# A change to a kernel

A Trainium2 kernel in raw Bass. Each change is traced through the code before it is run; then its result is given, and at the end why.

## The inputs

From the reference program:

~~~python
D_MODEL = 1024
BATCH = 1
SEQ = 512
DEPTH = 2
CHUNK = 64
Q_BLOCK = 128
EPS = 1e-6
MLA_HEADS = 6
MLA_Q_RANK = 256
MLA_KV_RANK = 128
MLA_NOPE = 64
MLA_ROPE = 32
MLA_V = 64
ROPE_THETA = 10000.0
DIFF_HEADS = 6
DIFF_QK = 32
DIFF_V = 2 * DIFF_QK
CH_HEADS = 4
CH_HD = 64
CH_LEFT = 8
CH_BAND = (CH_LEFT + 1) * CHUNK
REL_MAX = 256
N_REL = REL_MAX + CHUNK
MLA_WIDTH = MLA_HEADS * MLA_V
DIFF_WIDTH = DIFF_HEADS * DIFF_V
CH_WIDTH = CH_HEADS * CH_HD
MIX_WIDTH = MLA_WIDTH + DIFF_WIDTH + CH_WIDTH
IN_MLA = MLA_Q_RANK + MLA_KV_RANK + MLA_ROPE
IN_DIFF = 2 * DIFF_HEADS * 2 * DIFF_QK + DIFF_HEADS * DIFF_V
IN_CH = 3 * CH_WIDTH
IN_WIDTH = IN_MLA + IN_DIFF + IN_CH
D_FF = 2816
CONV_W = 3
DEPTH_2 = 1
N_HEADS_ATTN = 8
HEAD_DIM = 64
D_ATTN = N_HEADS_ATTN * HEAD_DIM
D_SSM = D_MODEL // 2
SSM_GROUP = 16
N_SSM_GROUPS = D_SSM // SSM_GROUP
SSM_STATE = 64
DT_MIN = 1e-3
DT_MAX = 1e-1
N_EXPERT_GROUPS = 4
EXPERTS_PER_GROUP = 8
TOP_K = 2
D_EXPERT = D_MODEL // 4
def setup_inputs(seed=0):
    out = dict(first_inputs(seed))
    for name, value in second_inputs(seed + 1).items():
        if name != "x":
            out[name + "_2"] = value
    return out
def setup_inputs(seed=0):
    import zlib
    import numpy as np
    out = dict(_drawn_inputs(seed))
    spreads = {}
    factors = {'mla_q_norm': 3.001,
     'mla_kv_norm': 2.957,
     'diff_norm': 3.172,
     'mla_out_norm': 2.887,
     'chunk_out_norm': 4.49,
     'norm_mix_g_2': 2.827,
     'q_norm_g_2': 7.855,
     'k_norm_g_2': 5.667,
     'ssm_A_re_2': 64.0,
     'ssm_B_im_2': 2.765,
     'ssm_C_re_2': 2.673,
     'b_router_group_2': 29.057,
     'b_router_expert_2': 8.0,
     'ssm_C_im_2': 2.835,
     'norm_ffn_g_2': 3.905}
    for name, (base, spread) in spreads.items():
        noise = np.random.default_rng([zlib.crc32(name.encode()), seed]).standard_normal(out[name].shape)
        drawn = base * np.exp(spread * noise) if base else spread * noise
        out[name] = __import__('jax').numpy.asarray(drawn.astype(out[name].dtype))
    for name, factor in factors.items():
        out[name] = (out[name] * factor).astype(out[name].dtype)
    return out
~~~

## The kernel

This version passes the check below. Parts that the changes do not touch are left out, as marked.

~~~python
import math
from contextlib import ExitStack
import concourse.bass as bass
from concourse import mybir
F32 = mybir.dt.float32
F32R = mybir.dt.float32r
I32 = mybir.dt.int32
ALU = mybir.AluOpType
ACT = mybir.ActivationFunctionType
AX_X = mybir.AxisListType.X
P = 128
T = 512
D = 1024
KD = D // P
# ... lines 15 to 28 left out
SLOT = 2 * KD * P
RING = 3
# ... lines 31 to 61 left out
for _name, _n in (("ident", P), ("ones", P), ("block64", P), ("inv_freq", 1), ("phase", 1), ("sign", 1), ("eps", 1),
# ... lines 63 to 81 left out
PBUF = 10
# ... lines 83 to 88 left out
    order = []
# ... lines 90 to 140 left out
SSM = D // 2
# ... lines 142 to 145 left out
NE = EG * EPG
DE = D // 4
NR = EG + NE
BIG = 1e30
U32 = mybir.dt.uint32
HROWS = FD + 2
ROWS = P // 2
STEPS = NE // 2
MAX_MORE = T * 2 // (ROWS + 1)
LISTS = 32
assert STEPS + MAX_MORE <= LISTS
EXPERT_SLOTS = 5
EXPERT_WORDS = KD * 2 * DE + 2 * D
# ... lines 159 to 176 left out
    order = []
# ... lines 178 to 231 left out
def build(nc, a, out):
    with ExitStack() as ctx:
        def sb(name, shape, dt=F32):
            return ctx.enter_context(nc.sbuf_tensor(name, shape, dt))
        def sem(name):
            return ctx.enter_context(nc.semaphore(name))
# ... lines 238 to 244 left out
        ring = [sb(f"ring{s}", [P, SLOT]) for s in range(RING)]
# ... lines 246 to 282 left out
        vt = part(NQ * VCOLS).rearrange("p (c v) -> p c v", c=NQ)
        assert used[0] == H_HIGH_AT * T
        pt = [part(NQ * T).rearrange("p (c t) -> p c t", c=NQ) for _ in range(2)]
        sq3 = vm.rearrange("p c v -> p (c v)").rearrange("p (c t) -> p c t", c=3)
        rope_tmp = [pos_i.bitcast(F32), rstd[:, 0, :]]
        osq = work[:, 0:KD * T].rearrange("p (c t) -> p c t", c=KD)
        act_ff = work[:, 0:JF * T].rearrange("p (c t) -> p c t", c=JF)
        conv = [work[:, (JF + n) * T:(JF + n + 1) * T] for n in range(4)]
        sil = [work[:, (JF + 4 + n) * T:(JF + 5 + n) * T] for n in range(2)]
        orst = [work[:, (KD + n) * T:(KD + n + 1) * T] for n in range(5)]
        powers = [work[:, (41 + n) * T:(42 + n) * T] for n in range(2)]
        power_tmp = [work[:, 43 * T:43 * T + T // 2], work[:, 43 * T + T // 2:44 * T]]
        s5 = sb("s5", [P, 20, ST])
        s5r, s5cr, s5ci, s5nci, s5ang, s5sc, s5a, s5b, s5den, s5t = (
            s5[:, 0, :], s5[:, 1, :], s5[:, 2, :], s5[:, 3, :], s5[:, 4:6, :], s5[:, 6:8, :], s5[:, 8:10, :],
            s5[:, 10:12, :], s5[:, 12, :], s5[:, 13:15, :])
        vpow = sb("vpow", [P, 9, 2, ST])
        cmix = [sb(f"cmix{n}", [P, 4, P]) for n in range(2)]
        act_high = [act_high_first[:, n, :] for n in range(EARLY)] + [h_high[:, n, :] for n in range(KD)]
        act_high += [h_low[:, n, :] for n in range(KD)] + [act_high_last[:]]
        act_part = [work[:, (JF + 6 + n) * T:(JF + 7 + n) * T] for n in range(EARLY)] + [h_part[:, n, :] for n in range(KD)]
        act_part += [h[:, n, :] for n in range(KD)] + [conv[0]]
        used[0] = 0
        qa = part(FH * T).rearrange("p (h t) -> p h t", h=FH)
        ka = part(FH * T).rearrange("p (h t) -> p h t", h=FH)
        va = part(NQ * FH * FD).rearrange("p (c v) -> p c v", c=NQ)
        us = part(YT * T).rearrange("p (c t) -> p c t", c=YT)
        ys = part(YT * T).rearrange("p (c t) -> p c t", c=YT)
        gates = part(2 * KD * T).rearrange("p (c t) -> p c t", c=2 * KD)
        wtab = [extra[:, 2 * n * T:2 * (n + 1) * T].rearrange("p (c t) -> p c t", c=2) for n in range(2)]
        zs = [extra[:, (4 + 2 * n) * T:(6 + 2 * n) * T].rearrange("p (c t) -> p c t", c=2) for n in range(2)]
        cs = [extra[:, (8 + 4 * n) * T:(12 + 4 * n) * T].rearrange("p (c t) -> p c t", c=4) for n in range(2)]
        fg = [extra[:, n * T:(n + 1) * T] for n in range(5)]
        y5 = [rstd[:, 0, :], rstd[:, 1, :]]
# ... lines 317 to 323 stand in the diff
        rows_at = experts[:, 0:2 * NQ * D].rearrange("p (c d) -> p c d", c=2 * NQ)
        result = experts[:, 2 * NQ * D:3 * NQ * D].rearrange("p (c d) -> p c d", c=NQ)
        chosen = work[:, 44 * T - 2 * NQ * (P + LISTS):]
        rt = sb("rt", [P, 9, NQ, NE])
        rs = sb("rs", [P, 24, NQ])
        logits = sb("logits", [P, NQ, NR])
        where_i = sb("where_i", [P, 3, 2 * NQ], I32)
        where_f = sb("where_f", [P, 2, 2 * NQ])
        pad = sb("pad", [P, LISTS])
        gather_list = sb("gather_list", [P, LISTS], I32)
        scatter_list = sb("scatter_list", [P, LISTS], I32)
        gather_now = sb("gather_now", [P, 1], I32)
        scatter_now = sb("scatter_now", [P, 1], I32)
        ends = sb("ends", [P, 6, NE])
        ends_i = sb("ends_i", [P, 3, NE], I32)
        block_f = sb("block_f", [P, 2])
        more_i = sb("more_i", [1, 2, LISTS], I32)
        steps_i = sb("steps_i", [1, 1], I32)
        powers_d = nc.dram_tensor("powers_d", [ST, P, 2 * T], F32, kind="Internal").ap()
        hrows_d = nc.dram_tensor("hrows_d", [T + 1, D], F32, kind="Internal").ap()
        yrows_d = nc.dram_tensor("yrows_d", [2 * T + 1, D], F32, kind="Internal").ap()
        bank = [ctx.enter_context(nc.psum_tensor(f"bank{b}", [P, T], F32)) for b in range(8)]
        def c(name, n=None):
            lo, hi = CON[name]
            return con[:, lo:hi] if n is None else con[:, lo + n:lo + n + 1]
        def c2(name, n=None):
            lo, hi = CON2[name]
            return con2[:, lo:hi] if n is None else con2[:, lo + n:lo + n + 1]
        def g(name, n):
            lo = PAR[name][0]
            return par[:, lo + n:lo + n + 1]
        pe_done = sem("pe_done")
        x_in = sem("x_in")
# ... lines 357 to 421 left out
        v_out = sem("v_out")
        g_out = sem("g_out")
        z_ready = sem("z_ready")
        z_step = sem("z_step")
        rotated = sem("rotated")
        cmix_step = sem("cmix_step")
        cmixed = sem("cmixed")
        y_step = sem("y_step")
        y_sig = sem("y_sig")
        gelued = sem("gelued")
        glu_sig = sem("glu_sig")
        glued = sem("glued")
        ssm_mixed = sem("ssm_mixed")
        maxed2 = sem("maxed2")
        exped2 = sem("exped2")
        inv2 = sem("inv2")
        scaled2 = sem("scaled2")
        turned2 = sem("turned2")
        head_out2 = sem("head_out2")
        mix_step = sem("mix_step")
        mixed = sem("mixed")
        x_added2 = sem("x_added2")
        r_step = sem("r_step")
        r_exp = sem("r_exp")
        ranked = sem("ranked")
        chosen_at = sem("chosen_at")
        block_expert = sem("block_expert")
        turned_out = sem("turned_out")
        hrows_out = sem("hrows_out")
        spare_zero = sem("spare_zero")
        expert_in = [sem(f"expert_in{n}") for n in range(EXPERT_SLOTS)]
        expert_down_in = [sem(f"expert_down_in{n}") for n in range(EXPERT_SLOTS)]
        more_in = sem("more_in")
# ... lines 455 to 461 stand in the diff
        silu2 = sem("silu2")
        hidden = sem("hidden")
        h_turn_done = sem("h_turn_done")
        h_turned = sem("h_turned")
        down_done = sem("down_done")
        y_evac = sem("y_evac")
        y_out = [sem(f"y_out{n}") for n in range(2)]
        y_more = sem("y_more")
        list_copied = sem("list_copied")
        list_ready = sem("list_ready")
        planned = sem("planned")
        rows_in = [sem(f"rows_in{n}") for n in range(NQ)]
        x_back = sem("x_back")
        comb_step = sem("comb_step")
        final_out = sem("final_out")
        block = ctx.enter_context(nc.Block())
        @block.sync
        def _(sp):
            sp.dma_start(con[:], a["con"]).then_inc(con_in, 16)
            sp.dma_start(con2[:], a["con2"]).then_inc(con_in, 16)
            sp.dma_start(pos_i[:], a["pos"].to_broadcast([P, T])).then_inc(pos_in, 16)
            sp.dma_start(posc_i[:], a["posc"]).then_inc(pos_in, 16)
            sp.dma_start(x[:], a["x"]).then_inc(x_in, 16)
            def load(l, n, src):
                if n >= RING:
                    sp.wait_ge(pe_done, done(l, *last_use(n - RING)))
                else:
                    sp.wait_ge(pe_done, done(l, *last_use(n - RING + LAYER_BLOCKS)) - PER_LAYER)
                sp.dma_start(ring[n % RING][:, 0:block_words(n)], src).then_inc(arrived[n % RING], 16)
            for l in range(LAYERS):
                sp.wait_ge(layer_end, l + 1)
                sp.dma_start(par[:], a["par"][l]).then_inc(par_in, 16)
                sp.dma_start(rel[:], a["rel"][l]).then_inc(par_in, 16)
# ... lines 495 to 505 left out
                with sp.Fori(1, JF // RING) as r:
                    for s in range(RING):
                        sp.wait_ge(pe_done, r * (2 * RING) + (done(l, "ffn_in", s, 1) - 2 * RING))
                        slot = (BLOCK_FFN_IN + s) % RING
                        sp.dma_start(ring[slot][:], a["w_ffn_in"][l * JF + r * RING + s]).then_inc(arrived[slot], 16)
# ... lines 511 to 514 left out
            def load2(n, src):
# ... lines 516 to 519 left out
                sp.dma_start(ring[n % RING][:], src).then_inc(arrived[n % RING], 16)
# ... lines 521 to 534 left out
                    else:
                        sp.wait_ge(qk_norm, 8)
                        sp.wait_ge(cum_in, 32)
                    sp.dma_start(wtab[st % 2], powers_d[st].rearrange("p (c t) -> p c t", c=2))\
                      .then_inc(powers_in[st % 2], 16)
            sp.wait_ge(cmixed, ST)
            for n in range(B2_GLU, B2_MOE):
                load2(n, a["w2_rest"][n - B2_GLU])
            def load_expert(e):
                slot = e % EXPERT_SLOTS
                at = slot * EXPERT_WORDS
                sp.dma_start(experts[:, at:at + KD * 2 * DE], a["experts"][e, :, 0:KD * 2 * DE]).then_inc(expert_in[slot], 16)
                sp.dma_start(experts[:, at + KD * 2 * DE:at + EXPERT_WORDS], a["experts"][e, :, KD * 2 * DE:])\
                  .then_inc(expert_down_in[slot], 16)
            sp.wait_ge(pe_done, done2("w_out2", KD - 1))
            for e in range(EARLY_EXPERTS, EXPERT_SLOTS):
                load_expert(e)
            for e in range(EXPERT_SLOTS, NE):
                sp.wait_ge(down_done, 2 * ((e - EXPERT_SLOTS) // 2 + 1))
                load_expert(e)
            sp.wait_ge(planned, 1)
            more = sp.value_load(steps_i[0:1, 0:1], min_val=0, max_val=MAX_MORE - 1) + 1
            sp.sem_inc(more_in, 16)
            sp.sem_inc(more_down_in, 16)
            with sp.Fori(0, more) as i:
                e = sp.value_load(more_i[0:1, 0, bass.ds(i, 1)], min_val=0, max_val=NE - 1)
                at = sp.value_load(more_i[0:1, 1, bass.ds(i, 1)], min_val=0, max_val=(EXPERT_SLOTS - 1) * EXPERT_WORDS)
                sp.wait_ge(down_done, i * 2 + 2 * (STEPS - 2))
                sp.sem_inc(more_free, 1)
                sp.wait_ge(more_in, i * 16 + 16)
                sp.sem_inc(more_free, 1)
                sp.dma_start(experts[:, bass.ds(at, KD * 2 * DE)], a["experts"][e, :, 0:KD * 2 * DE]).then_inc(more_in, 16)
                sp.wait_ge(more_down_in, i * 16 + 16)
                sp.sem_inc(more_free, 1)
# ... lines 569 to 576 stand in the diff
            for tc in range(NQ):
                sp.wait_ge(final_out, 2 * (tc + 1))
                sp.dma_start(out[tc * P:(tc + 1) * P, :], result[:, tc, :]).then_inc(stored, 16)
            sp.wait_ge(stored, NQ * 16)
        @block.tensor
        def _(pe):
            order = []
            def finish(ins, *name):
                order.append(name)
                return ins.then_inc(pe_done, 1)
            def weights(l, n):
                pe.wait_ge(arrived[n % RING], l * (LAYER_BLOCKS // RING * 16) + 16 * (n // RING + 1))
                return ring[n % RING]
            def norm_sum(i, dst, *name):
                for k in range(KD):
                    pe.wait_ge(squares, i * KD + (k + 1))
                    ins = pe.matmul(dst[:], c("ones"), h[:, k, :], start=k == 0, stop=k == KD - 1)
                if name:
                    finish(ins, *name)
                else:
                    ins.then_inc(pe_done, 1)
            pe.sem_inc(pe_done, PER_LAYER)
            pe.wait_ge(con_in, 32)
            for l in range(LAYERS):
                norm_sum(l * 2, bank[7], "norm", 0)
                def three(dst, high, low, at, k):
                    pe.matmul(dst, high[:, at], h_high[:, k, :], start=k == 0, stop=False)
                    pe.matmul(dst, high[:, at], h_low[:, k, :], start=False, stop=False)
                    return pe.matmul(dst, low[:, at], h_high[:, k, :], start=False, stop=k == KD - 1)
                def first_two(i, n0, slot, names, b0=0):
                    pe.wait_ge(w_split, l * SPLITS + (n0 + 1))
                    for k in range(KD):
                        pe.wait_ge(h_split, l * (3 * KD) + (i * KD + k + 1))
# ... lines 610 to 629 left out
                for b in range(TOKEN_BLOCKS):
# ... lines 631 to 633 left out
                    for tc in range(NQ):
# ... lines 635 to 640 left out
                        for k in range(KD):
                            at = slice(k * nw, (k + 1) * nw)
                            dst = bank[t % 4][:, 0:nw]
                            pe.matmul(dst, h_high[:, k, tok], w_high[n % 2][:, at], start=k == 0, stop=False)
                            pe.matmul(dst, h_low[:, k, tok], w_high[n % 2][:, at], start=False, stop=False)
                            ins = pe.matmul(dst, h_high[:, k, tok], w_low[n % RING][:, at], start=False, stop=k == KD - 1)
# ... lines 647 to 668 left out
                for step, n in attention_order():
                    if step == "scores":
# ... lines 671 to 678 left out
                        elif n == 0:
# ... lines 680 to 682 left out
                        if kind == "mla":
                            kq = NOPE + ROPE
                            pe.matmul(s[:, 0:nk], qm[0:kq, hd, i * P:(i + 1) * P], km[0:kq, hd, 0:nk], start=True, stop=False)
                            ins = pe.matmul(s[:, i * P:nk], c("ident"), c("mask"), start=False, stop=True)
                        elif kind == "diff":
# ... lines 688 to 695 left out
                    elif step == "turn":
# ... lines 697 to 703 left out
                        for kc in range(i + 1):
                            ins = pe.transpose(bank[3 + n % 2][:, kc * P:(kc + 1) * P],
                                               probs[:, maps[0] % PBUF, kc * P:(kc + 1) * P], c("ident"))
                        finish(ins, "turn", n)
                    else:
# ... lines 709 to 714 left out
                        for kc in range(NQ):
                            if kind == "mla":
                                v = vm[:, kc, hd * MLA_V:(hd + 1) * MLA_V]
                            elif kind == "diff":
# ... lines 719 to 741 left out
                def ffn_in(slot, j, jj, used_up):
                    par_ = jj % 2
                    pe.wait_ge(w_split, j + (l * SPLITS + (SPLIT_FFN + 1)))
                    for s in range(2):
# ... lines 746 to 749 left out
                        if isinstance(j, int):
# ... lines 751 to 756 left out
                with pe.Fori(1, JF // BODY) as r:
# ... lines 758 to 763 left out
                for m in range(KD):
                    if m >= 2:
                        pe.wait_ge(x_added, l * (2 * KD) + (KD + m - 1))
                    for b, name in enumerate(("ffn_half", "ffn_out")):
                        pe.wait_ge(w_split, l * SPLITS + (SPLIT_OUT + 2 * m + b + 1))
                        low = w_low[(BLOCK_FFN_OUT + 2 * m + b) % RING]
                        for k in range(JF // 2):
# ... lines 771 to 774 left out
                            dst = bank[4 + m % 2][:]
                            pe.matmul(dst, w_high[b][:, at], act_high[kk], start=kk == 0, stop=False)
                            pe.matmul(dst, w_high[b][:, at], act_low[:, kk, :], start=False, stop=False)
                            ins = pe.matmul(dst, low[:, at], act_high[kk], start=False, stop=kk == JF - 1)
# ... lines 779 to 783 left out
            def weights2(n):
                pe.wait_ge(arrived[n % RING], RING0 + 16 * (n // RING + 1))
                return ring[n % RING]
# ... lines 787 to 815 left out
            for b in range(2):
                w = weights2(B2_V + b)
                for tc in range(NQ):
                    if b:
                        pe.wait_ge(v_out, tc + 1)
                    elif tc == 0:
# ... lines 822 to 826 left out
            for st in range(ST + 1):
                if st < ST:
# ... lines 829 to 832 left out
                    elif st == 0:
# ... lines 834 to 841 left out
                    elif st == 0:
# ... lines 843 to 877 left out
            for step, n in attention2_order():
                if step == "scores2":
# ... lines 880 to 884 left out
                    elif n == 0:
# ... lines 886 to 889 left out
                    finish(pe.matmul(s[:, i * P:nk], c("ident"), c2("causal"), start=False, stop=True), "scores2", n)
                elif step == "turn2":
# ... lines 892 to 895 left out
                    for kc in range(i + 1):
                        ins = pe.transpose(bank[3 + n % 2][:, kc * P:(kc + 1) * P], probs2[:, n % PBUF2, kc * P:(kc + 1) * P], c("ident"))
# ... lines 898 to 927 left out
            norm_sum(2 * LAYERS + 2, bank[7], "norm2", 2)
            for k in range(KD):
                pe.wait_ge(normed, (2 * LAYERS + 2) * KD + k + 1)
                for tc in range(NQ):
                    ins = pe.matmul(bank[tc][:, 0:NR], h[:, k, tc * P:(tc + 1) * P],
                                    con2[:, CON2["w_router"][0] + k * NR:CON2["w_router"][0] + (k + 1) * NR],
                                    start=k == 0, stop=k == KD - 1)
                    if k == KD - 1:
                        finish(ins, "router", tc)
            for n in range(2 * NQ):
                if n >= 4:
                    pe.wait_ge(turned_out, n - 3)
                for k in range(4):
                    f = 4 * (n % 2) + k
                    ins = pe.transpose(bank[4 + n % 4][:, k * P:(k + 1) * P], h[:, f, n // 2 * P:(n // 2 + 1) * P], c("ident"))
                finish(ins, "ht", n)
            pe.wait_ge(ranked, 1)
            for j in range(NQ):
                ins = pe.matmul(bank[0][:, 0:NE], c("ones"), rt[:, 4, j, :], start=j == 0, stop=j == NQ - 1)
            finish(ins, "count", 0)
            for tc in range(NQ):
                for j in range(tc + 1):
                    ins = pe.matmul(bank[1][:, tc * NE:(tc + 1) * NE], c("ones") if j < tc else c2("before"), rt[:, 4, j, :],
                                    start=j == 0, stop=j == tc)
                finish(ins, "rank", tc)
            pe.wait_ge(chosen_at, 2)
            for n in range(2 * NQ):
                ins = pe.matmul(bank[2][:, 0:LISTS], chosen[:, n * P:(n + 1) * P],
                                chosen[:, 2 * NQ * P + n * LISTS:2 * NQ * P + (n + 1) * LISTS],
                                start=n == 0, stop=n == 2 * NQ - 1)
            finish(ins, "lists", 0)
            pe.wait_ge(block_expert, 1)
            finish(pe.matmul(bank[3][0:1, 0:LISTS], block_f[:, 0:1], con[:, CON["ident"][0]:CON["ident"][0] + LISTS],
# ... lines 961 to 972 stand in the diff
                if not (isinstance(p, int) and p == 0):
                    pe.wait_ge(hidden, p)
                if at is None:
                    for e in (2 * p, 2 * p + 1):
                        pe.wait_ge(expert_in[e % EXPERT_SLOTS], 16 * (e // EXPERT_SLOTS + 1))
                else:
                    pe.wait_ge(more_in, p * 16 - 16 * (STEPS - 2))
                    pe.wait_ge(planned, 1)
                for k in range(KD):
                    if at is None:
                        for s in range(2):
                            o = (2 * p + s) % EXPERT_SLOTS * EXPERT_WORDS + k * 2 * DE
                            ins = pe.matmul(bank[2][s * ROWS:(s + 1) * ROWS, :], xgt[:, k * P + s * ROWS:k * P + (s + 1) * ROWS],
                                            experts[:, o:o + 2 * DE], start=k == 0, stop=k == KD - 1)
                    else:
                        ins = pe.matmul(bank[2][:], xgt[:, k * P:(k + 1) * P], experts[:, bass.ds(at + k * 2 * DE, 2 * DE)],
                                        start=k == 0, stop=k == KD - 1)
                ins.then_inc(gated, 1)
            def h_turn(p):
                pe.wait_ge(hidden, p + 1)
                for k in range(2):
                    ins = pe.transpose(bank[4][:, k * P:(k + 1) * P], hh[:, 1, k * P:(k + 1) * P], c("ident"))
                ins.then_inc(h_turn_done, 1)
            def down(p, at=None):
                pe.wait_ge(h_turned, p + 1)
                if not (isinstance(p, int) and p == 0):
                    pe.wait_ge(y_evac, p * 2)
                if at is None:
                    for e in (2 * p, 2 * p + 1):
                        pe.wait_ge(expert_down_in[e % EXPERT_SLOTS], 16 * (e // EXPERT_SLOTS + 1))
                else:
                    pe.wait_ge(more_down_in, p * 16 - 16 * (STEPS - 2))
                    pe.wait_ge(planned, 1)
                for hf in range(2):
                    for k in range(2):
                        w = KD * 2 * DE + k * D + hf * T
                        if at is None:
                            for s in range(2):
                                o = (2 * p + s) % EXPERT_SLOTS * EXPERT_WORDS + w
                                ins = pe.matmul(bank[5 + hf][s * ROWS:(s + 1) * ROWS, :], hgt[:, k * P + s * ROWS:k * P + (s + 1) * ROWS],
                                                experts[:, o:o + T], start=k == 0, stop=k == 1)
                        else:
                            ins = pe.matmul(bank[5 + hf][:], hgt[:, k * P:(k + 1) * P], experts[:, bass.ds(at + w, T)],
# ... lines 1016 to 1018 left out
            for p in range(STEPS):
# ... lines 1020 to 1024 left out
            more = pe.value_load(steps_i[0:1, 0:1], min_val=0, max_val=MAX_MORE - 1) + 1
            def slot_of(i):
                return pe.value_load(more_i[0:1, 1, bass.ds(i, 1)], min_val=0, max_val=(EXPERT_SLOTS - 1) * EXPERT_WORDS)
            with pe.Fori(0, more - 1) as i:
                at = slot_of(i)
                gate_up(i + STEPS, at)
                x_turn(i + (STEPS + 1))
                h_turn(i + STEPS)
                down(i + STEPS, at)
            last = more + (STEPS - 1)
            at = slot_of(more - 1)
# ... lines 1036 to 1038 left out
            for tc in range(NQ):
                for hf in range(2):
                    if tc == NQ - 1:
                        pe.wait_ge(y_evac, more * 2 + 2 * STEPS)
                    elif tc == 1:
                        pe.wait_ge(hidden, more + STEPS)
                    elif tc == 2:
                        pe.wait_ge(h_turned, more + STEPS)
                    for k in range(4):
                        ins = pe.transpose(bank[BACK[2 * tc + hf]][:, k * P:(k + 1) * P], x[:, 4 * hf + k, tc * P:(tc + 1) * P], c("ident"))
                    ins.then_inc(x_back, 1)
        @block.gpsimd
        def _(pool):
# ... lines 1052 to 1075 left out
            def power_table(st):
                def step(ins):
                    pool.drain()
                step(pool.memset(powers[0][:, 0:1], 1.0))
                step(pool.memset(powers[1][:, 0:1], 0.0))
                for k in range(9):
                    w = 2 ** k
                    vr = vpow[:, k, 0, bass.ds(st, 1)].to_broadcast([P, w])
                    vi = vpow[:, k, 1, bass.ds(st, 1)].to_broadcast([P, w])
                    re, im = powers[0][:, 0:w], powers[1][:, 0:w]
                    t0, t1 = power_tmp[0][:, 0:w], power_tmp[1][:, 0:w]
                    step(pool.tensor_tensor(t0, re, vr, ALU.mult))
                    step(pool.tensor_tensor(t1, im, vi, ALU.mult))
                    step(pool.tensor_tensor(powers[0][:, w:2 * w], t0, t1, ALU.subtract))
                    step(pool.tensor_tensor(t0, re, vi, ALU.mult))
                    step(pool.tensor_tensor(t1, im, vr, ALU.mult))
                    step(pool.tensor_tensor(powers[1][:, w:2 * w], t0, t1, ALU.add))
                pool.dma_start(powers_d[st], work[:, 41 * T:43 * T]).then_inc(powers_out, 16)
                pool.drain()
            for l in range(LAYERS):
                for t in range(NPB):
                    scale_probs(l, t)
                with pool.Fori(l * (ST // LAYERS), (l + 1) * (ST // LAYERS)) as st:
                    power_table(st)
            pool.wait_ge(f_step, 10)
            pool.dma_start(qa[FD:FD + 1, :, :], fg[3][0:FH, :]).then_inc(cum_in, 16)
            pool.dma_start(ka[FD + 1:FD + 2, :, :], fg[4][0:FH, :]).then_inc(cum_in, 16)
            for st in range(ST):
                pool.wait_ge(z_ready, 2 * (st + 1))
                pool.wait_ge(powers_in[st % 2], 16 * (st // 2 + 1))
                if st >= 2:
                    pool.wait_ge(pe_done, done2("C", st - 2))
                w, z, o = wtab[st % 2], zs[st % 2], cs[st % 2]
                pool.tensor_tensor(o[:, 0, :], w[:, 0, :], z[:, 0, :], ALU.mult)
                pool.tensor_tensor(o[:, 1, :], w[:, 1, :], z[:, 1, :], ALU.mult)
# ... lines 1111 to 1125 stand in the diff
            def copy_list(dst, src, count):
                pool.tensor_copy(dst, src).then_inc(list_copied, 1)
                pool.wait_ge(list_copied, count)
# ... lines 1129 to 1152 stand in the diff
                act.activation(rstd[:, 0, :], bank[7][:], ACT.Ln, scale=1.0 / D, bias=c("eps")).then_inc(logs, 1)
                act.wait_ge(logs, i + 1)
                act.activation(rstd[:, 1, :], rstd[:, 0, :], ACT.Exp, scale=-0.5).then_inc(rstd_ready, 1)
            act.wait_ge(con_in, 32)
            act.activation(s5[:, 15, :], c2("log_dt"), ACT.Exp).then_inc(s5_act, 1)
            act.wait_ge(s5_step, 2)
            act.activation(s5r, s5a[:, 0, :], ACT.Exp).then_inc(s5_act, 1)
            act.wait_ge(s5_step, S5_ANGLE)
            act.activation(s5sc, s5ang, ACT.Sin).then_inc(s5_act, 1)
            act.wait_ge(trig_angle, 12)
            act.activation(trig[:], tmp[0][:], ACT.Sin).then_inc(trig_sin, 1)
            act.wait_ge(x_in, 16)
            act.preload_act_table_set("natural_log_exp_and_others")
            for l in range(LAYERS):
                for k in range(KD):
                    if k == 0:
                        act.wait_ge(layer_end, l + 1)
                    act.activation(h[:, k, :], x[:, k, :], ACT.Square).then_inc(squares, 1)
                def split_high(n, par_, words=SLOT):
                    act.wait_ge(w_lowered, n + (l * SPLITS + 1))
                    act.activation(w_high[par_][:, 0:words], w_part[par_][:, 0:words], ACT.Copy).then_inc(w_split, 1)
                split_high(0, 0)
                act.wait_ge(pe_done, done(l, "norm", 0))
                root(l * 2)
                act.wait_ge(lam_step, l * 5 + 2)
                act.activation(lam[:, 2:4], lam[:, 0:2], ACT.Exp).then_inc(lam_exp, 1)
                split_high(1, 1)
                for k in range(KD):
                    act.wait_ge(h_lowered, l * (3 * KD) + (k + 1))
                    act.activation(h_high[:, k, :], h_part[:, k, :], ACT.Copy).then_inc(h_split, 1)
                for t in range(14):
                    act.wait_ge(pe_done, done(l, "feature", t))
                    if t < 3:
                        act.activation(cqkv[:, t, :], bank[t % 4][:], ACT.Copy).then_inc(feature_out, 1)
                    elif t == 3:
# ... lines 1188 to 1192 left out
                    else:
                        scale = 1.0 if 7 <= t < 10 or t >= 12 else (c("diff_q", t - 4) if t < 7 else CH_SCALE)
                        dst = {4: 0, 5: 1, 6: 2, 7: 3, 8: 4, 9: 5, 10: 6, 11: 7, 12: 8, 13: 9}[t]
                        act.activation(qk[:, dst, :], bank[t % 4][:], ACT.Copy, scale=scale).then_inc(feature_out, 1)
# ... lines 1197 to 1271 left out
                def conv_g(tap, s, j):
                    lo = PAR["conv_w"][0] + tap * 2 * JF + s * JF
                    if isinstance(j, int):
                        return par[:, lo + j:lo + j + 1]
                    return par[:, bass.ds(j + lo, 1)]
# ... lines 1277 to 1284 left out
                with act.Fori(1, JF // 2 - 1) as r:
# ... lines 1286 to 1392 left out
            def act_x_turn(p):
                for hf in range(2):
                    act.wait_ge(x_turn_done, p * 2 + (hf + 1))
                    if not (isinstance(p, int) and p == 0):
                        act.wait_ge(gated, p)
                    act.activation(xgt[:, hf * T:(hf + 1) * T], bank[hf][:], ACT.Copy).then_inc(x_turned, 1)
# ... lines 1399 to 1402 left out
            for p in range(STEPS):
# ... lines 1404 to 1406 left out
            more = act.value_load(steps_i[0:1, 0:1], min_val=0, max_val=MAX_MORE - 1) + 1
            with act.Fori(STEPS, more + (STEPS - 1)) as p:
                act_silu(p)
                act_x_turn(p + 1)
            act_silu(more + (STEPS - 1))
        @block.vector
        def _(dve):
# ... lines 1414 to 1418 left out
            def normalise(i, dst, gain):
                dve.wait_ge(rstd_ready, i + 1)
                for k in range(KD):
                    dve.scalar_tensor_tensor(dst[:, k, :], x[:, k, :], gain(k), rstd[:, 1, :], ALU.mult, ALU.mult)\
# ... lines 1423 to 1489 left out
            for l in range(LAYERS):
# ... lines 1491 to 1497 left out
                def mask_and_lower(slot, par_, words, count):
                    dve.tensor_scalar(w_part[par_][:, 0:words].bitcast(I32), ring[slot][:, 0:words].bitcast(I32), HIGH_BITS,
                                      None, ALU.bitwise_and).then_inc(w_masked, 1)
                    dve.wait_ge(w_masked, count)
                    dve.tensor_tensor(w_low[slot][:, 0:words], ring[slot][:, 0:words], w_part[par_][:, 0:words],
# ... lines 1503 to 1533 left out
                def rope(src, dst, scale, n):
# ... lines 1535 to 1541 left out
                    return dve.tensor_tensor(dst, rope_tmp[0][64:96, :], rope_tmp[1][64:96, :], ALU.add)
# ... lines 1543 to 1587 left out
                for u, (kind, hd, m, i) in enumerate(MAPS):
# ... lines 1589 to 1591 left out
                    if kind != "mla":
                        dst = probs[:, u % PBUF, 0:nk]
# ... lines 1594 to 1597 left out
                        dve.tensor_tensor_reduce(dst, near, s, unit, 3.0e38, ALU.add, ALU.min, stat[:, 0, u:u + 1])\
# ... lines 1599 to 1633 left out
                def split(j, jj):
                    n = BLOCK_FFN_IN + jj
                    dve.wait_ge(arrived[n % RING], l * (LAYER_BLOCKS // RING * 16)
                                + (0 if isinstance(j, int) else r * (BODY // RING * 16)) + 16 * (n // RING + 1))
# ... lines 1638 to 1641 left out
                def conv_g(tap, s, j):
                    lo = PAR["conv_w"][0] + tap * 2 * JF + s * JF
                    return par[:, lo + j:lo + j + 1] if isinstance(j, int) else par[:, bass.ds(j + lo, 1)]
                def conv_rest(j, jj):
# ... lines 1646 to 1658 left out
                    hidden_j = act_ff[:, j:j + 1, :] if isinstance(j, int) else act_ff[:, bass.ds(j, 1), :]
                    dve.tensor_tensor(hidden_j, sil[par_].rearrange("p (a t) -> p a t", a=1),
                                      conv[2 * par_].rearrange("p (a t) -> p a t", a=1), ALU.mult).then_inc(ffn_act, 1)
                with dve.Fori(0, JF // BODY) as r:
# ... lines 1663 to 1721 left out
            for t in range(8):
                dve.wait_ge(qk_rst, t + 1)
                dst = qa if t < 4 else ka
                gain = s5[:, 16, 0:1] if t < 4 else c2("k_gain")
                for s_ in range(2):
                    r = 64 * s_
                    dve.scalar_tensor_tensor(dst[0:FD, 2 * (t % 4) + s_, :], gates[r:r + 64, t, :], gain[r:r + 64, :],
# ... lines 1729 to 1733 left out
            def c_mix(st):
                w = ring[(B2_S + 3 * (st // 4)) % RING]
# ... lines 1736 to 1881 left out
            r_do(dve.tensor_scalar(ends[:, 4, :], ends[:, 4, :], float(P), float(STEPS * P - ROWS), ALU.mult, ALU.add))
# ... lines 1883 to 1897 left out
            rows = c2("index").rearrange("p (o r) -> p o r", o=1).to_broadcast([P, 2 * NQ, P])
            columns = c2("index")[:, 0:LISTS].rearrange("p (o r) -> p o r", o=1).to_broadcast([P, 2 * NQ, LISTS])
            def each(v, w):
                return v.rearrange("p (n o) -> p n o", o=1).to_broadcast([P, 2 * NQ, w])
            in_pair = chosen[:, 2 * NQ * P:].rearrange("p (n r) -> p n r", n=2 * NQ)
            dve.tensor_tensor(chosen[:, 0:2 * NQ * P].rearrange("p (n r) -> p n r", n=2 * NQ), rows, each(where_f[:, 0, :], P),
                              ALU.is_equal).then_inc(chosen_at, 1)
            r_do(dve.tensor_tensor(in_pair, columns, each(where_f[:, 1, :], LISTS), ALU.is_equal))
            dve.tensor_tensor(in_pair, in_pair, each(c2("place"), LISTS), ALU.mult).then_inc(chosen_at, 1)
            r_do(dve.tensor_scalar(ends[:, 5, :], ends[:, 3, :], c2("partition"), None, ALU.is_le))
            r_do(dve.tensor_reduce(block_f[:, 1:2], ends[:, 5, :], AX_X, ALU.add))
            dve.tensor_scalar(block_f[:, 0:1], block_f[:, 1:2], float(NE - 1), None, ALU.min).then_inc(block_expert, 1)
            r_do(dve.tensor_scalar(steps_i[:], ends[0:1, 3, NE - 1:NE], 1.0, -1.0, ALU.max, ALU.add))
            r_do(dve.tensor_copy(more_i[:, 1, :], c2("more_at")[0:1, :]))
            dve.wait_ge(pe_done, done2("lists", 0))
            r_do(dve.tensor_scalar(pad[:], bank[2][:, 0:LISTS], 0.0, c2("spare"), ALU.is_equal, ALU.mult))
            r_do(dve.scalar_tensor_tensor(scatter_list[:], bank[2][:, 0:LISTS], -1.0, pad[:], ALU.add, ALU.add))
            dve.tensor_scalar(gather_list[:], scatter_list[:], 1, None, ALU.logical_shift_right).then_inc(listed, 1)
            dve.wait_ge(pe_done, done2("experts", 0))
            dve.tensor_copy(more_i[:, 0, :], bank[3][0:1, 0:LISTS]).then_inc(planned, 1)
            dve.wait_ge(r_exp, 2)
            r_do(dve.tensor_reduce(rs[:, 5, :], ge, AX_X, ALU.add))
            r_do(dve.tensor_scalar(rs[:, 6, :], rs[:, 4, :], 1.0, None, ALU.add))
            r_do(dve.tensor_tensor(rs[:, 5, :], rs[:, 5, :], rs[:, 6, :], ALU.mult))
            r_do(dve.reciprocal(rs[:, 7, :], rs[:, 5, :]))
            r_do(dve.tensor_tensor(rs[:, 8, :], rs[:, 7, :], rs[:, 4, :], ALU.mult))
            def dve_hidden(p):
                dve.wait_ge(silu2, p + 1)
                dve.tensor_tensor(hh[:, 1, :], hh[:, 0, :], bank[2][:, DE:2 * DE], ALU.mult).then_inc(hidden, 1)
            def dve_h_turn(p):
                dve.wait_ge(h_turn_done, p + 1)
                dve.tensor_copy(hgt, bank[4][:, 0:2 * P]).then_inc(h_turned, 1)
            def dve_y(p):
# ... lines 1931 to 1948 stand in the diff
            for tc in range(NQ):
                dve.wait_ge(rows_in[tc], 16)
                for hf in range(2):
                    n = 2 * tc + hf
                    half = slice(hf * T, (hf + 1) * T)
                    dve.wait_ge(x_back, n + 1)
                    dve.scalar_tensor_tensor(result[:, tc, half], rows_at[:, 2 * tc, half], rs[:, 7, tc:tc + 1], bank[BACK[n]][:],
                                             ALU.mult, ALU.add).then_inc(comb_step, 1)
                    dve.wait_ge(comb_step, n + 1)
                    dve.scalar_tensor_tensor(result[:, tc, half], rows_at[:, 2 * tc + 1, half], rs[:, 8, tc:tc + 1], result[:, tc, half],
                                             ALU.mult, ALU.add).then_inc(final_out, 1)
YSTEPS = 4
S5_ANGLE = 11
S5_STEPS = 27
R_EXP = 1 + 4 + 1 + 4 + 1 + 1 + 1 + 4 + 1 + 1 + 4 + 2
def layout(inputs):
    import numpy as np
    f = np.float32
    def arr(name):
        return np.asarray(inputs[name])
    def tiles(w, cols):
        k = w.shape[0] // P
        return w.reshape(k, P, cols).transpose(1, 0, 2).reshape(P, k * cols)
    def columns(v):
        return v.reshape(-1, P).T
    L = LAYERS
    a = {}
    a["x"] = arr("x")[0].T.reshape(KD, P, T).transpose(1, 0, 2)
    pos = arr("positions")
    a["pos"] = pos.reshape(1, T)
    a["posc"] = columns(pos[0])
    con = np.zeros((P, CON_W), f)
    def put(name, v):
        con[:, CON[name][0]:CON[name][1]] = v
    put("ident", np.eye(P, dtype=f))
# ... lines 1984 to 2075 left out
    order = np.r_[ucol:ucol + SSM, 0:fcol]
# ... lines 2077 to 2097 left out
    gate, up = (two(name).reshape(NE, KD, P, DE).transpose(0, 2, 1, 3) for name in ("w_expert_gate", "w_expert_up"))
    down = two("w_expert_down").reshape(NE, 2, P, D).transpose(0, 2, 1, 3).reshape(NE, P, 2 * D)
    a["experts"] = np.concatenate([np.concatenate([gate, up], 3).reshape(NE, P, KD * 2 * DE), down], 2)
    return {f"in_{k}": np.ascontiguousarray(v) for k, v in a.items()}
def kernel(**inputs):
# ... lines 2103 to 2109 left out
    out = nc.dram_tensor("out", (T, D), F32, kind="ExternalOutput").ap()
    build(nc, args, out)
    r = run(nc, [arrays], core_ids=[0])
    return r.results[0]["out"].reshape(1, T, D)
~~~

## The check

Each version is built for the chip and then run in the instruction-level simulator with its race detector on. The run must end, and the outputs must be finite and agree with the reference within bounds. A version can fail by a data race, a semaphore race, a deadlock, NaN or inf, wrong values, a read of memory that it has not written, or a refusal by the build. The simulator fills memory that was never written with NaN and refuses most reads of bytes that still belong to an earlier tile.

## Change 1, to the kernel above

~~~diff
--- before.py
+++ after.py
@@ -317,7 +317,7 @@
         ptb = [extra[:, 4 * n * T:4 * (n + 1) * T].rearrange("p (c t) -> p c t", c=NQ) for n in range(2)]
         probs2 = extra[:, 8 * T:(8 + PBUF2) * T].rearrange("p (b t) -> p b t", b=PBUF2)
         ht = [ring[tc // 2][:, tc % 2 * D:(tc % 2 + 1) * D] for tc in range(NQ)]
-        xg, yo = ring[2][:, 0:D], [ring[2][:, D:2 * D], ring[0][:, 0:D]]
+        xg, yo = [ring[2][:, 0:D], ring[1][:, 0:D]], [ring[2][:, D:2 * D], ring[0][:, 0:D]]
         xgt = rstd.rearrange("p c t -> p (c t)")
         hh = cmix[0].rearrange("p c d -> p (c d)").rearrange("p (c d) -> p c d", c=2)
         hgt = cmix[1].rearrange("p c d -> p (c d)")[:, 0:2 * P]
@@ -455,7 +455,8 @@
         more_free = sem("more_free")
         more_down_in = sem("more_down_in")
         listed = sem("listed")
-        gathered = sem("gathered")
+        gathered = [sem(f"gathered{n}") for n in range(2)]
+        gathered_more = sem("gathered_more")
         x_turn_done = sem("x_turn_done")
         x_turned = sem("x_turned")
         gated = sem("gated")
@@ -569,8 +570,8 @@
                 sp.dma_start(experts[:, bass.ds(at + KD * 2 * DE, 2 * D)], a["experts"][e, :, KD * 2 * DE:])\
                   .then_inc(more_down_in, 16)
             for n in range(2):
-                sp.wait_ge(y_out[n], STEPS // 2 * 16)
-            sp.wait_ge(y_more, more * 16)
+                sp.wait_ge(y_out[n], (STEPS // 2 - n) * 16)
+            sp.wait_ge(y_more, more * 16 + 16)
             yrows = yrows_d[0:2 * T, :].rearrange("(c p j) d -> c p (j d)", p=P, j=2)
             for tc in range(NQ):
                 sp.dma_start(rows_at[:, 2 * tc:2 * tc + 2, :].rearrange("p j d -> p (j d)"), yrows[tc]).then_inc(rows_in[tc], 16)
@@ -961,12 +962,16 @@
                              start=True, stop=True), "experts", 0)
             assert order == SECOND_OUT
             def x_turn(p):
-                pe.wait_ge(gathered, p * 16 + 16)
+                if isinstance(p, int):
+                    pe.wait_ge(gathered[p % 2], p // 2 * 16 + 16)
+                else:
+                    pe.wait_ge(gathered_more, p * 16 - 16 * STEPS)
+                rows = xg[p % 2 if isinstance(p, int) else 0]
                 for hf in range(2):
                     if not (isinstance(p, int) and p == 0):
                         pe.wait_ge(x_turned, p * 2 + (hf - 1))
                     for k in range(4):
-                        ins = pe.transpose(bank[hf][:, k * P:(k + 1) * P], xg[:, (4 * hf + k) * P:(4 * hf + k + 1) * P], c("ident"))
+                        ins = pe.transpose(bank[hf][:, k * P:(k + 1) * P], rows[:, (4 * hf + k) * P:(4 * hf + k + 1) * P], c("ident"))
                     ins.then_inc(x_turn_done, 1)
             def gate_up(p, at=None):
                 pe.wait_ge(x_turned, p * 2 + 2)
@@ -1111,15 +1116,15 @@
                 pool.tensor_tensor(o[:, 2, :], w[:, 0, :], z[:, 1, :], ALU.mult)
                 pool.tensor_tensor(o[:, 3, :], w[:, 1, :], z[:, 0, :], ALU.mult).then_inc(rotated, 1)
             pool.wait_ge(pe_done, done2("w_out2", KD - 1))
-            pool.memset(xg, 0.0).then_inc(spare_zero, 1)
+            pool.memset(xg[0], 0.0).then_inc(spare_zero, 1)
             pool.wait_ge(spare_zero, 1)
-            pool.dma_start(hrows_d[T:T + 1, :], xg[0:1, :]).then_inc(hrows_out, 16)
+            pool.dma_start(hrows_d[T:T + 1, :], xg[0][0:1, :]).then_inc(hrows_out, 16)
             for tc in range(NQ):
                 pool.wait_ge(turned_out, 2 * (tc + 1))
                 pool.dma_start(hrows_d[tc * P:(tc + 1) * P, :], ht[tc]).then_inc(hrows_out, 16)
-            def gather(rows):
-                pool.indirect_dma_start(xg, None, hrows_d, bass.IndirectOffsetOnAxis(rows.bitcast(U32), 0),
-                                        bounds_check=T, oob_is_err=False).then_inc(gathered, 16)
+            def gather(rows, dst, done_):
+                pool.indirect_dma_start(dst, None, hrows_d, bass.IndirectOffsetOnAxis(rows.bitcast(U32), 0),
+                                        bounds_check=T, oob_is_err=False).then_inc(done_, 16)
             def scatter(rows, src, done_):
                 pool.indirect_dma_start(yrows_d, bass.IndirectOffsetOnAxis(rows.bitcast(U32), 0), src, None,
                                         bounds_check=2 * T, oob_is_err=False).then_inc(done_, 16)
@@ -1129,24 +1134,30 @@
                 pool.sem_inc(list_ready, 1)
             pool.wait_ge(hrows_out, 16 * (NQ + 1))
             pool.wait_ge(listed, 1)
-            gather(gather_list[:, 0:1])
+            gather(gather_list[:, 0:1], xg[0], gathered[0])
+            gather(gather_list[:, 1:2], xg[1], gathered[1])
             for p in range(STEPS):
-                pool.wait_ge(x_turn_done, 2 * p + 2)
-                gather(gather_list[:, p + 1:p + 2])
-                pool.wait_ge(y_evac, 2 * p + 2)
-                scatter(scatter_list[:, p:p + 1], yo[p % 2], y_out[p % 2])
+                if p + 2 <= STEPS:
+                    pool.wait_ge(x_turn_done, 2 * p + 2)
+                    gather(gather_list[:, p + 2:p + 3], xg[p % 2], gathered[p % 2])
+                if p:
+                    pool.wait_ge(y_evac, 2 * p)
+                    if p >= 2:
+                        pool.wait_ge(y_out[p % 2], (p - 2) // 2 * 16 + 16)
+                    scatter(scatter_list[:, p - 1:p], yo[(p - 1) % 2], y_out[(p - 1) % 2])
             pool.wait_ge(planned, 1)
             more = pool.value_load(steps_i[0:1, 0:1], min_val=0, max_val=MAX_MORE - 1) + 1
             with pool.Fori(0, more - 1) as i:
                 pool.wait_ge(x_turn_done, i * 2 + (2 * STEPS + 2))
                 copy_list(gather_now[:], gather_list[:, bass.ds(i + (STEPS + 1), 1)], i * 2 + 1)
-                gather(gather_now[:])
-                pool.wait_ge(y_evac, i * 2 + (2 * STEPS + 2))
-                copy_list(scatter_now[:], scatter_list[:, bass.ds(i + STEPS, 1)], i * 2 + 2)
+                gather(gather_now[:], xg[0], gathered_more)
+                pool.wait_ge(y_evac, i * 2 + 2 * STEPS)
+                copy_list(scatter_now[:], scatter_list[:, bass.ds(i + (STEPS - 1), 1)], i * 2 + 2)
                 scatter(scatter_now[:], yo[0], y_more)
-            pool.wait_ge(y_evac, more * 2 + 2 * STEPS)
-            copy_list(scatter_now[:], scatter_list[:, bass.ds(more + (STEPS - 1), 1)], more * 2 - 1)
-            scatter(scatter_now[:], yo[0], y_more)
+            for n in range(2):
+                pool.wait_ge(y_evac, more * 2 + (2 * STEPS - 2 + 2 * n))
+                copy_list(scatter_now[:], scatter_list[:, bass.ds(more + (STEPS - 2 + n), 1)], more * 2 + (n - 1))
+                scatter(scatter_now[:], yo[0], y_more)
         @block.scalar
         def _(act):
             def root(i):
@@ -1931,18 +1942,20 @@
                 for hf in range(2):
                     dve.wait_ge(down_done, p * 2 + (hf + 1))
                     if not isinstance(p, int):
-                        dve.wait_ge(y_more, p * 16 - 16 * STEPS)
+                        dve.wait_ge(y_more, p * 16 - 16 * (STEPS - 1))
+                    elif p == STEPS - 1:
+                        dve.wait_ge(y_out[0], STEPS // 2 * 16)
                     elif p >= 2:
                         dve.wait_ge(y_out[p % 2], p // 2 * 16)
-                    dst = yo[p % 2 if isinstance(p, int) else 0]
+                    dst = yo[p % 2 if isinstance(p, int) and p < STEPS - 1 else 0]
                     dve.tensor_copy(dst[:, hf * T:(hf + 1) * T], bank[5 + hf][:]).then_inc(y_evac, 1)
-            for p in range(STEPS + 1):
+            for p in range(STEPS):
                 dve_hidden(p)
                 dve_h_turn(p)
                 dve_y(p)
             dve.wait_ge(planned, 1)
             more = dve.value_load(steps_i[0:1, 0:1], min_val=0, max_val=MAX_MORE - 1) + 1
-            with dve.Fori(STEPS + 1, more + STEPS) as p:
+            with dve.Fori(STEPS, more + STEPS) as p:
                 dve_hidden(p)
                 dve_h_turn(p)
                 dve_y(p)
~~~

### Trace

1. Hunks in order.
- `xg` becomes a list: `ring[2][:, 0:D]` and `ring[1][:, 0:D]`. `yo` is unchanged: `ring[2][:, D:2D]` and `ring[0][:, 0:D]`.
- Semaphore `gathered` becomes two, and `gathered_more` is new.
- The SP tail waits `y_out[n]` at `(8 - n) * 16` and `y_more` at `more * 16 + 16`.
- PE `x_turn` picks its semaphore and its `rows` buffer by parity for integer p, otherwise `gathered_more` and `xg[0]`.
- Pool: the memset and spare row use `xg[0]`, and `gather` takes a destination and a semaphore.
- Pool: two gathers are issued ahead, scatters lag one step, and the dynamic loop and tail are shifted by one.
- DVE: `dve_y` has new waits and destinations; the static range is 16 steps and the Fori starts at 16.

2. Numbers: NE = 32, STEPS = 16, MAX_MORE = 1024 // 65 = 15, LISTS = 32. `more` is 1 to 15. Steps run 0 to `more + 15`.

3. Does `xg[1]` overlay live data? `ring[1][:, 0:D]` is `ht[2]`, read by the hrows DMA for tc = 2. Pool runs `pool.wait_ge(hrows_out, 16 * (NQ + 1))`, which is 80: the spare row and four tiles, the full total, so every byte has been read. Both gathers are issued after it on the same engine. `xg[1]` meets neither `yo` buffer. Earlier weight reads of ring[1] precede the `ht` contents already waited for. The `xg[0]` memset and its row DMA are covered by the same 80.

4. Static gathers. Before the loop: g0 to `xg[0]`, g1 to `xg[1]`. Then p = 0 issues g2, p = 1 issues g3, and p = 14 issues g16 (14 + 2 <= 16). p = 15 issues none. Even gathers 0 to 16 are nine, so `gathered[0]` ends at 144; odd ones are eight, so `gathered[1]` ends at 128. PE for p = 16 waits 16 // 2 * 16 + 16 = 144; for p = 15 it waits 7 * 16 + 16 = 128. Both are reached.

5. Could g2 overwrite rows PE still transposes? `pool.wait_ge(x_turn_done, 2 * p + 2)` at p = 0 asks 2, both halves of x_turn(0). At p = 14 it asks 30, the end of x_turn(14), before g16 takes `xg[0]`. The Trainium skill's DMA page warns that two DMAs in flight on one semaphore can meet a count early. Here g(p+2) starts only after x_turn(p), which itself waited for g(p), so each semaphore has one gather in flight.

6. Dynamic gathers. The left-out PE line calls are not shown for the static body, but the shown `x_turn(i + (STEPS + 1))` starts at 17, so the static part must end at 16. For i = 0 PE waits `gathered_more` at 17 * 16 - 256 = 16. Pool trip 0 waits `x_turn_done` 34 (x_turn(16) finished), copies column 17 and gathers into `xg[0]`. For i = 13 PE asks 224, and pool has issued 14 gathers. The highest column is 30, inside 32. Rewriting `gather_now` at trip i is safe because the 2i + 34 wait implies PE has seen the previous gather's full count.

7. Static scatters. p = 0 issues none. p = 1 waits `y_evac` 2 and scatters column 0 from `yo[0]` on `y_out[0]`. p = 2 waits `y_evac` 4 and `y_out[0]` 16, then column 1 from `yo[1]`. p = 15 waits `y_evac` 30 and `y_out[1]` at 13 // 2 * 16 + 16 = 112, then column 14 from `yo[0]`. Even scatters 0 to 14 are eight, 128; odd 1 to 13 are seven, 112. SP asks exactly 128 and 112. Padding entries at partition 127 of successive scatters name a shared spare row; the added `y_out` wait orders those writes.

8. Is `yo` overwritten early? dve_y(2) waits `y_out[0]` 16, scatter 0. dve_y(14) waits 112 on `y_out[0]`, scatters 0 to 12. dve_y(15) is sent to `yo[0]`, holding step 14, and waits 8 * 16 = 128, which includes scatter 14. The parity break is therefore closed by `dve.wait_ge(y_out[0], STEPS // 2 * 16)`. dve_y(16) is now dynamic and waits `y_more` at 16, the scatter of step 15. A middle p = 20 waits 80, steps 15 to 19.

9. Dynamic scatters. Trip i waits `y_evac` 2i + 32, meaning step 15 + i evacuated, and copies column i + 15 from `yo[0]`. Can `scatter_now` still be in use by the previous scatter? dve_y(15 + i) waited `y_more` at 16i before its evacuation, so all earlier scatters had finished. Trip 0 has no predecessor for `scatter_now`, and scatter 14 was awaited by dve_y(15).

10. Tail. n = 0 waits `y_evac` 2 * more + 30 and takes column more + 14; n = 1 waits 2 * more + 32 and takes column more + 15, the last step. dve_y(more + 15) waits `y_more` 16 * more: more - 1 loop scatters plus n = 0. SP's `more * 16 + 16` matches more + 1 scatters.

11. `list_copied`: loop trips use counts 2i + 1 and 2i + 2, ending at 2 * more - 2. The tail asks 2 * more - 1 and 2 * more. No value is repeated or skipped. The only shown `list_ready` use is the increment.

12. Does the lag form a cycle? Pool at p = 2 waits `x_turn_done` 6; x_turn(2) needs g2 (issued at p = 0) and the ScalarE evacuation of x_turn(1), which waits `gated` 1, the end of gate_up(0). dve_y(2) needs scatter 0, issued at pool p = 1 after x_turn(1) and step 0's evacuation, both earlier. At the joint, pool trip 0 waits for x_turn(16), whose g16 was issued at p = 14. The shown dynamic PE body puts x_turn(17 + i) before down(16 + i), and the gather that x_turn(17) needs is pool trip 0's, issued before that trip waits for `y_evac` 32. Step 15's evacuation needs scatter 14, issued at p = 15 before the loop. dve_y(15 + i) needs the scatter of trip i - 1. Every edge points back.

13. DVE loop bounds: static steps 0 to 15, then 16 to more + 15, the same set of steps as before. `planned` is waited for before `value_load`, and the `dve_hidden` and `dve_h_turn` thresholds are in p and continue unbroken. PE `down` keeps its `y_evac` 2p wait, so banks 5 and 6 stay ordered.

14. Operands: the gather destination is a [128, 1024] SBUF slice on Pool, the same shape as before; no SBUF or PSUM grows. Two more semaphores are declared. The total cannot be formed because declarations are left out, against 256 on the core.

15. SP reuses `experts` for `rows_at` only after all `y_out` and `y_more` totals, so every scatter has landed in `yrows_d` before it is read.

16. Weighing: no failing count was found. The riskiest new access is dve_y(15) writing `yo[0]` straight after step 14 used it, closed by the `y_out[0]` wait at 128; next is reuse of `scatter_now`, closed by `dve.wait_ge(y_more, p * 16 - 16 * (STEPS - 1))`. The remaining doubt is in the left-out lines of the PE static loop. The forecast is that the version passes.

Verdict before the run: it passes the check (chance of passing: 90 in 100).

### Result

The version passed the check. It also gave the right result on a Trainium2 chip.

## Why change 1 passed

A near version failed with a data race:

~~~text
RaceCondition: Single-core race (core 0)
WRITE(yrows_d) without proper synchronization with prior op WRITE(yrows_d) that updates y_out0 to 16, but this WRITE only waited on y_out0 >= 0. Both are SDMA packets (numbered per (queue, engine) ring, over the whole run, in the order their producers registered them): prior is packet #27 on SWDGE queue 0 (qPoolDynamic) engine 15; current is packet #29 on SWDGE queue 0 (qPoolDynamic) engine 15: same ring (engine 15), but no packet from #27 up to (not including) #29 carries DMB or WB, and a bit on the later packet itself orders nothing before it. Remedy: DMB or WB on the earlier packet (or one  [cut]
[cut]
~~~

From that version to this one:

~~~diff
--- before.py
+++ after.py
@@ -1143,4 +1143,6 @@
                 if p:
                     pool.wait_ge(y_evac, 2 * p)
+                    if p >= 2:
+                        pool.wait_ge(y_out[p % 2], (p - 2) // 2 * 16 + 16)
                     scatter(scatter_list[:, p - 1:p], yo[(p - 1) % 2], y_out[(p - 1) % 2])
             pool.wait_ge(planned, 1)
~~~

Scatters now trail the steps by one, and consecutive static scatters to `yrows_d` use different source buffers and semaphores. Scatter 1 could therefore start while scatter 0 is still writing. The added `pool.wait_ge(y_out[p % 2], (p - 2) // 2 * 16 + 16)` closes this. At p = 2 it asks `y_out[0]` 16, which is scatter 0. At p = 15 it asks `y_out[1]` 112, the seventh odd scatter, 13. Later scatters are ordered through the DVE waits: 128 on `y_out[0]`, then `y_more`.

Without that line, the near version's message names a write that takes `y_out0` to 16, which is scatter 0. The later write waited only for `y_out0 >= 0` and is likely scatter 1. The rule is in the message and in the Trainium skill's DMA page: sharing an engine and a queue does not order two DMAs.

The old kernel had no such wait either. There scatter 0 was issued before gather 2. If the left-out static PE order matches the printed dynamic body, down(1) followed x_turn(2), which waited for gather 2. By the DMA page, that gather's strongly ordered increment lands after the earlier writes on each engine. Now gather 2 is issued before scatter 0, so it gives no cover.

The trace in hindsight. The forecast was right. Step 7 decided it: it recounted the `y_out` wait at p = 2 and p = 15 and named the ordering of writes to `yrows_d` as its purpose. Steps 8 to 10 carry the order through scatters 14, 15 and the tail. Step 6 infers from the dynamic body that the static PE calls end at x_turn(16), and step 12 also leans on left-out PE and ScalarE lines; the passing run settles both doubts for these inputs. Step 7's shared spare row rests on the `pad` lines, with the value of `c2("spare")` not printed. Step 16 ranks the `yo[0]` reuse as riskiest, while the near run shows the scatter-to-scatter order was the fragile place; step 7 had already closed it.

To carry over. When indirect scatters that can name the same row of one DRAM tensor are delayed or moved past gathers, check that each scatter is issued only after the previous one's full completion count, or after another wait that covers it. Check too whether a gather's completion had been supplying that order before the move.
